# A change to a kernel

A Trainium2 kernel in raw Bass. Each change is traced through the code before it is run; then its result is given, and at the end why.

## The inputs

From the reference program:

~~~python
D_MODEL = 1024
BATCH = 1
SEQ = 256
DEPTH = 1
DEC_BATCH = 8
DEC_SEQ = 1
PAST_LEN = 2048
PAGE_SIZE = 128
A_HEADS = 8
HEAD_DIM = 64
A_WIDTH = A_HEADS * HEAD_DIM
PATTERNS = ((128, 1), (512, 4), (2048, 16))
MAX_WINDOW = 2048
BLOCK = 128
NUM_BUCKETS = 32
MAX_DISTANCE = 2048
SCALE = HEAD_DIM ** -0.5
NEG = -1e30
R_HEADS = 8
R_HEAD = 64
R_WIDTH = R_HEADS * R_HEAD
DECAY_LORA = 64
AAA_LORA = 64
GATE_LORA = 128
GN_EPS = 64e-5
N_RWKV_COLS = 3 * R_WIDTH + DECAY_LORA + AAA_LORA + GATE_LORA
N_IN_COLS = 3 * A_WIDTH + N_RWKV_COLS + 2 * D_MODEL
N_EXPERTS = 32
TOP_K = 4
D_EXPERT = D_MODEL
SWIGLU_LIMIT = 7.0
SWIGLU_ALPHA = 1.702
MOE_BLOCK = 128
RMS_EPS = 1e-6
kernel_name = 'dilated_rwkv7_moe_hybrid_step'
_drawn_inputs = setup_inputs
def setup_inputs(seed: int = 0) -> dict:
    key = jax.random.key(seed)
    ks = iter(jax.random.split(key, 40))
    nrm = lambda shape, scale: jax.random.normal(next(ks), shape, jnp.float32) * scale
    wbuf = min(MAX_WINDOW, PAST_LEN)
    L = DEPTH
    return {
        'x_prompt': nrm((BATCH, SEQ, D_MODEL), 1.0),
        'x_sample': nrm((DEC_BATCH, DEC_SEQ, D_MODEL), 1.0),
        'cache_k': nrm((L, DEC_BATCH, wbuf, A_HEADS, HEAD_DIM), 1.0),
        'cache_v': nrm((L, DEC_BATCH, wbuf, A_HEADS, HEAD_DIM), 1.0),
        'state_wkv': nrm((L, DEC_BATCH, R_HEADS, R_HEAD, R_HEAD), 0.3),
        'state_shift': nrm((L, DEC_BATCH, N_RWKV_COLS), 1.0),
        'rel_bias': nrm((NUM_BUCKETS, A_HEADS), 0.3),
        'ln1': 1.0 + nrm((L, D_MODEL), 0.01),
        'w_in': nrm((L, D_MODEL, N_IN_COLS), D_MODEL ** -0.5),
        'rwkv_mu': jax.random.uniform(next(ks), (L, N_RWKV_COLS), jnp.float32),
        'w0': jax.random.uniform(next(ks), (L, R_WIDTH), jnp.float32, -4.0, 1.0),
        'w_decay_up': nrm((L, DECAY_LORA, R_WIDTH), 0.5 * DECAY_LORA ** -0.5),
        'a0': nrm((L, R_WIDTH), 0.1),
        'w_a_up': nrm((L, AAA_LORA, R_WIDTH), AAA_LORA ** -0.5),
        'w_g_up': nrm((L, GATE_LORA, R_WIDTH), GATE_LORA ** -0.5),
        'k_k': 0.85 + nrm((L, R_WIDTH), 0.05),
        'k_a': 1.0 + nrm((L, R_WIDTH), 0.05),
        'r_k': nrm((L, R_HEADS, R_HEAD), 0.1),
        'gn_w': 1.0 + nrm((L, R_WIDTH), 0.01),
        'gn_b': nrm((L, R_WIDTH), 0.01),
        'w_branch_a': nrm((L, A_WIDTH, D_MODEL), A_WIDTH ** -0.5),
        'w_branch_b': nrm((L, R_WIDTH, D_MODEL), R_WIDTH ** -0.5),
        'w_out': nrm((L, D_MODEL, D_MODEL), D_MODEL ** -0.5),
        'ln2': 1.0 + nrm((L, D_MODEL), 0.01),
        'w_router': nrm((L, D_MODEL, N_EXPERTS), D_MODEL ** -0.5),
        'b_router': nrm((L, N_EXPERTS), 0.01),
        'w_gate_up': nrm((L, N_EXPERTS, D_MODEL, 2 * D_EXPERT), D_MODEL ** -0.5),
        'b_gate_up': nrm((L, N_EXPERTS, 2 * D_EXPERT), 0.01),
        'w_down': nrm((L, N_EXPERTS, D_EXPERT, D_MODEL), D_EXPERT ** -0.5),
        'b_down': nrm((L, N_EXPERTS, D_MODEL), 0.01),
        'ln_f': 1.0 + nrm((D_MODEL,), 0.01),
    }
def setup_inputs(seed=0):
    import zlib
    import numpy as np
    out = dict(_drawn_inputs(seed))
    spreads = {}
    factors = {'ln1': 2.77,
     'gn_w': 21.521,
     'gn_b': 36.812,
     'b_gate_up': 23.156,
     'b_down': 64.0,
     'ln_f': 166.049,
     'ln2': 4.089,
     'b_router': 4.273}
    for name, (base, spread) in spreads.items():
        noise = np.random.default_rng([zlib.crc32(name.encode()), seed]).standard_normal(out[name].shape)
        drawn = base * np.exp(spread * noise) if base else spread * noise
        out[name] = __import__('jax').numpy.asarray(drawn.astype(out[name].dtype))
    for name, factor in factors.items():
        out[name] = (out[name] * factor).astype(out[name].dtype)
    return out
~~~

## The kernel

This version passes the check below. Parts that the changes do not touch are left out, as marked.

~~~python
import concourse.bass as bass
from concourse import mybir
from contextlib import ExitStack
import numpy as np
F32 = mybir.dt.float32
I32 = mybir.dt.int32
ALU = mybir.AluOpType
ACT = mybir.ActivationFunctionType
AX = mybir.AxisListType
D = 1024
S = 256
NB = 8
T = S + NB
ROWS = [128, 128, NB]
NM = len(ROWS)
KD = D // 128
H = 8
# ... lines 18 to 24 left out
NE = 32
FE = 1024
SLOT = 64
OWN = NB
FREE = SLOT - OWN
PASSES = -(-S // FREE)
# ... lines 31 to 38 left out
CONST_NAMES = ["ident", "ones", "head_sum", "head_mean", "lo8", "up8", "up16", "up32", "strict", "incl",
# ... lines 40 to 97 left out
BA, BX, BG, BU, BY = ((1, 2), (3, 4)), 5, 6, 7, 0
GROUPS = [2, 3, 4, 0, 1, 5, 6]
GC = 6
def build(nc, A, O):
# ... lines 102 to 105 left out
    with ExitStack() as ctx:
        def sb(name, n, dt=F32, parts=128):
            return ctx.enter_context(nc.sbuf_tensor(name, [parts, n], dt))
        def sem(name):
            return ctx.enter_context(nc.semaphore(name))
        RING = sb("ring", 24576)
        WORK = sb("work", 28600)
        PS = [ctx.enter_context(nc.psum_tensor(f"ps{b}", [128, 512], F32)) for b in range(8)]
        def view(base, off, *dims):
            n = int(np.prod(dims))
            v = base[:, off:off + n]
            if len(dims) > 1:
                names = "abcd"[:len(dims)]
                v = v.rearrange("p (" + " ".join(names) + ") -> p " + " ".join(names),
                                **{k: d for k, d in zip(names[1:], dims[1:])})
            return v
# ... lines 122 to 127 left out
        C = {n: mats[:, i, :] for i, n in enumerate(CONST_NAMES)}
# ... lines 129 to 179 left out
        WIN = [view(RING, 6144 * i, KD, GC * 128) for i in range(2)]
        vn = view(RING, 0, NM, 512)
        ssb = view(RING, 1536, 2, 384)
        ptb = view(RING, 2304, 2, 384)
        qB = view(RING, 6144, NB, 512)
        own = view(RING, 11776, 512)
        Kb = [view(RING, 18432 + 1536 * i, 3, 512) for i in range(2)]
        kn = view(RING, 21504, NM, 512)
        PROD = [view(RING, 10240, 3, 512), view(RING, 23040, 3, 512)]
        Vb = [view(RING, 3072, 3, 512), view(RING, 4608, 3, 512), Kb[0], view(RING, 6144, 3, 512),
              view(RING, 7680, 3, 512), Kb[1], PROD[0], PROD[1]]
        B3 = view(RING, 12288, H, 384)
        scanY = view(RING, 15360, 4 * NCH, 2 * CH)
        pts = view(RING, 15360, 3, NB, 32)
        pvm = view(RING, 15360 + 768, 2, 512)
        biasS = view(RING, 17408, NKEY)
        s64 = view(RING, 17729, NKEY)
        scs = view(RING, 18050, 3, 64)
        qn = view(RING, 17729, 512)
        X = view(RING, 18432, NM, D)
        XS = view(RING, 18432 + 3072, NM, D)
# ... lines 201 to 207 left out
        arr = [view(RING, 2048 * i, 4, 4, 128) for i in range(10)]
        natV = view(RING, 20480, 2, 512)
        natK = view(RING, 20480 + 1024, 2, 512)
        natC = view(RING, 20480 + 2048, 2, 512)
        natB = view(RING, 20480 + 3072, 2, 512)
        aA, aAT, aL1T, aL2T, aBrk, aBrb, aAuk, aA2, aA2T, aI = arr
        HG = aA2
        AV = view(RING, 2048 * 2, 4, 4, 64)
        TT = view(RING, 0, NCH, 4, 128)
        Zc = view(RING, 2048 * 2, NCH, 4, 64)
        STd = view(RING, 2048 * 3, 4, 4, 128)
        STe = view(RING, 2048 * 9, 4, 4, 128)
        stc = [view(RING, 2048 * 6 + 256 * i, 4, 64) for i in range(NCH)]
        wkvn = view(WORK, 20744 + 5152, 4, 128)
        wa = view(RING, 2048 * 4, 4, D)
        wb = view(WORK, 20744, 4, D)
        wo = view(RING, 0, KD, D)
# ... lines 225 to 270 stand in the diff
        SEM = {}
        def S_(name):
            if name not in SEM:
                SEM[name] = sem(name)
            return SEM[name]
        def take(eng, job):
# ... lines 277 to 280 left out
        def psum(job, *dims, parts=128):
            return view(PS[bank[job]], 0, *dims)[:parts]
        class Chain:
# ... lines 284 to 289 left out
            def free(self, ins, job):
                ins.then_inc(evac[bank[job]], 1)
                self.eng.wait_ge(evac[bank[job]], turn[job])
# ... lines 293 to 302 left out
        def _(sp):
            def load(dst, src, name):
                sp.dma_start(dst, src).then_inc(S_(name), 16)
            def wait_pe(job):
                sp.wait_ge(full[bank[job]], turn[job])
            for m in range(2):
                load(X[:, m, :], A["x_prompt"][0, m * 128:(m + 1) * 128, :], f"ld_x{m}")
            load(X[:NB, 2, :], A["x_sample"][:, 0, :], "ld_x2")
            load(C["ident"], A["c_mats"][:, 0:128], "ld_ident")
# ... lines 312 to 318 stand in the diff
                                ("k_k", P_KK, 4), ("k_a", P_KA, 4), ("gn_w", P_GW, 4), ("gn_b", P_GB, 4)):
                load(par[at:at + n, :], row(name, n), "ld_par")
            load(par[P_RK:P_RK + 4, :], A["r_k"][0].rearrange("(c a) d -> c (a d)", a=2), "ld_par")
            load(ss[:NB, :], A["state_shift"][0], "ld_ss")
            load_win(0, "b")
            load(WORK[:, 128:128 * len(CONST_NAMES)], A["c_mats"][:, 128:], "ld_mats")
            load_win(1)
            load(wlora[0:64, 0, :], A["w_decay_up"][0], "ld_lora")
            load(wlora[64:128, 0, :], A["w_a_up"][0], "ld_lora")
            load(wlora[:, 1, :], A["w_g_up"][0], "ld_lora")
            load(relb[:32, :], A["rel_bias"], "ld_bias")
            load(hot_p[:32], A["c_hot_p"], "ld_bias")
            load(log_p[:H], A["c_log_p"], "ld_bias")
            load(hot_s[:32], A["c_hot_s"], "ld_bias")
            load(log_s[:64], A["c_log_s"], "ld_bias")
# ... lines 334 to 337 left out
            def load_cached(dst, src, b, name):
                for t, n, first, step in cuts:
                    rows = src[0, b, first:first + step * (n - 1) + 1:step].rearrange("s h d -> s (h d)")
                    load(dst[:n, t, :], rows, name)
            def load_new(dst, new, b, name):
                load(dst[96:97, 2, :], new[b:b + 1, 2, :], name)
            def load_v(v):
                load_cached(Vb[v], A["cache_v"], v, f"ld_v{v}")
                load_new(Vb[v], vn, v, f"ld_v{v}")
            sp.wait_ge(S_("kv_zero"), 1)
            for b in range(2):
                load_cached(Kb[b], A["cache_k"], b, f"ld_k{b}")
            after(sp, "kn2")
            for b in range(2):
                load_new(Kb[b], kn, b, f"ld_k{b}")
            for m in range(2):
                sp.dma_start(O["pk"][0, 0, m * 128:(m + 1) * 128].rearrange("s h d -> s (h d)"), kn[:, m, :]).then_inc(S_("st_out"), 16)
            sp.dma_start(O["sk"][0, :, 0].rearrange("b h d -> b (h d)"), kn[:NB, 2, :]).then_inc(S_("st_out"), 16)
            for b in range(2, NB):
                sp.wait_ge(S_("pool_prod"), b - 1)
                load_cached(Kb[b % 2], A["cache_k"], b, f"ld_k{b % 2}")
                load_new(Kb[b % 2], kn, b, f"ld_k{b % 2}")
            after(sp, "vn2")
            load_v(0)
            load_v(1)
            for m in range(2):
                sp.dma_start(O["pv"][0, 0, m * 128:(m + 1) * 128].rearrange("s h d -> s (h d)"), vn[:, m, :]).then_inc(S_("st_out"), 16)
            sp.dma_start(O["sv"][0, :, 0].rearrange("b h d -> b (h d)"), vn[:NB, 2, :]).then_inc(S_("st_out"), 16)
            sp.wait_ge(S_("pool_prod"), NB - 1)
            load_v(2)
            sp.wait_ge(S_("pool_prod"), NB)
            for v in (3, 4, 5):
                load_v(v)
            for v in (6, 7):
                sp.wait_ge(S_("s_red"), v + 1)
                load_v(v)
            wait_pe("s7")
            sp.wait_ge(S_("st_sv"), 32)
            for vh in range(2):
                for b in range(NB):
                    p0 = vh * 64 + b * H
                    load(svec[p0:p0 + H], sv_d[b].rearrange("x (h d) -> h x d", h=H), "ld_svec")
            after(sp, "Rp11")
            load(wa, A["w_branch_a"][0].rearrange("(k p) n -> p k n", p=128), "ld_wa")
            load(wb, A["w_branch_b"][0].rearrange("(k p) n -> p k n", p=128), "ld_wb")
            after(sp, "yt7")
            load(wo, A["w_out"][0].rearrange("(k p) n -> p k n", p=128), "ld_wo")
            sp.wait_ge(S_("ld_ysn"), 16)
# ... lines 386 to 397 stand in the diff
            for g in range(2):
# ... lines 399 to 423 stand in the diff
            def evacuate(job, dst, src, func=ACT.Copy, **kw):
                take(act, job)
                A_.free(nc.scalar.activation(dst, src, func, **kw), job)
            act.wait_ge(S_("eps"), 1)
            for m in range(NM):
                n = ROWS[m]
# ... lines 430 to 432 left out
            for m in range(NM):
                n = ROWS[m]
                A_.ready(nc.scalar.activation(rs1[:n, m:m + 1], sq1[:n, m:m + 1], ACT.Sqrt, bias=eps[:n], scale=1.0 / D), "rms1", m + 1)
# ... lines 436 to 451 left out
            for c in range(4):
# ... lines 453 to 455 left out
                A_(nc.scalar.activation(sgs[:, c, :], psum(job, T)[:, S:T], ACT.Sigmoid, bias=col))
                dst = scanX[:, c * NCH:(c + 1) * NCH, CH:2 * CH]
                A_.free(nc.scalar.activation(dst, psum(job, T)[:, 0:S].rearrange("p (a b) -> p a b", b=CH),
                                             ACT.Sigmoid, bias=col), job)
            for c in range(4):
                evacuate(f"la{c}", aT[:, c, :], psum(f"la{c}", T), ACT.Sigmoid, bias=parT[:, P_A0 + c:P_A0 + c + 1])
# ... lines 462 to 483 left out
            for i in range(NB // 2):
                act.dma_start(qB[:, 2 * i:2 * i + 2], qn_d[2 * i:2 * i + 2].unsqueeze(0).broadcast_to([128, 2, 512])).then_inc(S_(f"ld_qB{i}"), 16)
            act.dma_start(own, A["c_own"]).then_inc(S_("ld_own"), 16)
# ... lines 487 to 551 left out
            evacuate("wkv", wkvn[:64], psum("wkv", 4, 128, parts=64))
            act.dma_start(O["pwkv"][0, 0].rearrange("(c a) v k -> v c a k", a=2),
                          wkvn[:64].rearrange("p c (a k) -> p c a k", a=2)).then_inc(S_("st_wkv"), 16)
# ... lines 555 to 557 left out
            for c in range(4):
                evacuate(f"va{c}", e4w[:, c, :], psum(f"va{c}", T), ACT.Sqrt, bias=gn_eps)
            def rms2(i):
                m = MORDER[i]
                n = ROWS[m]
                after(act, "wo2" if m == 2 else f"wo{m}1")
                A_(nc.scalar.activation(h2[:n, m, :], acc[:n, m, :], ACT.Square, accum_out=sq1[:n, m:m + 1]))
                A_.ready(nc.scalar.activation(rs1[:n, m:m + 1], sq1[:n, m:m + 1], ACT.Sqrt, bias=eps[:n], scale=1.0 / D), "rms2", i + 1)
            def h2_T(m):
                for g in range(2):
                    evacuate(f"ht{m}{g}", h2T[:, 4 * g:4 * g + 4, m * 128:m * 128 + ROWS[m]], psum(f"ht{m}{g}", 4, ROWS[m]))
            rms2(0)
            rms2(1)
            h2_T(2)
            h2_T(0)
            rms2(2)
            h2_T(1)
            act.wait_ge(S_("st_wkv"), 16)
            for i, m in enumerate(MORDER):
                n = ROWS[m]
                act.wait_ge(S_("sel_r"), i + 1)
                A_.ready(nc.scalar.activation(rexp[:n, m, :], lgt[:n, m, 0:NE], ACT.Exp, bias=ngm[:n, m:m + 1]), "r_exp", i + 1)
            act.wait_ge(S_("gate_s_full"), 1)
            for g in range(2):
                nc.scalar.activation(gsT[g * 64:g * 64 + NE], PS[BG][0:NE, 0:NB], ACT.Copy).then_inc(S_("gate_s_out"), 1)
            def gathered(it):
                act.wait_ge(S_("xg_full"), it + 1)
                nc.scalar.activation(xg, PS[BX][:, :], ACT.Copy).then_inc(S_("xg_out"), 1)
            def gathered_T(it):
                act.wait_ge(S_("xgT_full"), it + 1)
                free = lambda t: t.rearrange("p c (h s) -> p c h s", h=2)[:, :, :, OWN:SLOT]
                nc.scalar.activation(free(xgT), free(PS[BX][:, :].rearrange("p (c s) -> p c s", c=4)), ACT.Copy)\
                  .then_inc(S_("xgT_out"), 1)
            for h_ in range(2):
                A_(nc.scalar.activation(xgT[:, :, h_ * SLOT:h_ * SLOT + OWN], h2T[:, 4 * h_:4 * h_ + 4, S:T], ACT.Copy))
# ... lines 593 to 595 left out
            A_(nc.scalar.activation(selgT[0:NE], PS[BX][0:NE, 0:256], ACT.Copy))
            nc.scalar.activation(selgT[64:64 + NE], PS[BX][0:NE, 0:256], ACT.Copy).then_inc(S_("selgT_out"), 1)
            act.wait_ge(S_("npass"), 1)
            nc.scalar.activation(lss[:1], lss[:1], ACT.Copy).then_inc(S_("y_out"), 1)
            passes = act.value_load(npass[0:1, 0:1], min_val=1, max_val=PASSES)
            with act.Fori(0, passes) as p:
                with act.Fori(0, NE) as ex:
                    it = act.snap(p * NE + ex)
                    act.wait_ge(S_("gt"), it + 1)
                    nc.scalar.activation(sg, gt, ACT.Sigmoid, scale=ALPHA).then_inc(S_("sg"), 1)
                    gathered(it + 1)
                    act.wait_ge(S_("selgT_full"), it + 1)
                    nc.scalar.activation(selgT, PS[BY][:, 0:256], ACT.Copy).then_inc(S_("selgT_out"), 1)
                    gathered_T(it + 1)
# ... lines 610 to 616 stand in the diff
            A_.ready(nc.scalar.activation(shift[:NB], accs[64:64 + NB], ACT.Copy), "samp_shift", 1)
            for i, m in enumerate(MORDER):
                n = ROWS[m]
                act.wait_ge(S_("acc_done"), i + 1)
                A_(nc.scalar.activation(h2[:n, m, :], acc[:n, m, :], ACT.Square, accum_out=sq1[:n, m:m + 1]))
                A_.ready(nc.scalar.activation(rs1[:n, m:m + 1], sq1[:n, m:m + 1], ACT.Sqrt, bias=eps[:n], scale=1.0 / D), "rms3", i + 1)
# ... lines 623 to 628 left out
        def _(pool):
# ... lines 630 to 638 left out
            pool.dma_start(B3[:, :, 128:384], bass.AP(bvec_d.tensor, 127, [[NREL - 1, 128], [128 * NREL, H], [1, 256]])).then_inc(S_("ld_B3"), 16)
            pool.dma_start(B3[:, :, 0:128], bass.AP(bvec_d.tensor, 255, [[NREL - 1, 128], [128 * NREL, H], [1, 128]])).then_inc(S_("ld_B3"), 16)
# ... lines 641 to 648 left out
            sw = A["state_wkv"][0].rearrange("b h v k -> (b h) v k")
# ... lines 650 to 683 left out
        def _(dve):
# ... lines 685 to 726 left out
            src, dst = scanX, scanY
            for i, reach in enumerate((1, 2, 4, 8, 16)):
                ins = tt(dst[:, :, CH:2 * CH], src[:, :, CH:2 * CH], src[:, :, CH - reach:2 * CH - reach], ALU.add)
                V.ready(ins, "scan_done", 1) if i == 4 else V(ins)
                src, dst = dst, src
# ... lines 732 to 775 left out
            def reduce_b(b):
                dve.wait_ge(S_("pool_prod"), b + 1)
                src = PROD[b % 2].rearrange("p t (h d) -> p t h d", h=H)
# ... lines 779 to 884 left out
            def transfer(c):
# ... lines 886 to 891 left out
                else:
                    V.ready(v.tensor_copy(stc[0], Zc[:, 0]), "state", 1)
                    dve.sem_inc(evac[bank[job]], 1)
# ... lines 895 to 920 left out
            for c in range(4):
# ... lines 922 to 926 left out
                V.ready(tt(y, y, gT_[:, c, :], ALU.mult), "obT", c + 1)
            for d in range(KD):
                merge("mb", 1, d)
                V.ready(tt(mixT[:, d, :], sgT[:, d, :], sgT[:, KD + d, :], ALU.add), "mix", d + 1)
            for t, value in ((lgt, BIG), (posx, 0.0), (yS, 0.0), (thr, 1.0), (gsamp, 0.0), (accs, 0.0)):
                V(v.memset(t, value))
            V.ready(v.memset(selgT, 0.0), "moe_zero", 1)
            def residual(m):
                n = ROWS[m]
                a = lambda g: acc[:n, m, g * 512:(g + 1) * 512]
                if m == 2:
                    take(dve, "wo2")
                    for j in range(4):
                        ins = tt(a(j % 2), PS[bank["wo2"]][32 * j:32 * j + n, :], a(j % 2), ALU.add)
                        V.free(ins, "wo2") if j == 3 else V(ins)
                else:
                    for g in range(2):
                        take(dve, f"wo{m}{g}")
                        V.free(tt(a(g), psum(f"wo{m}{g}", 512, parts=n), a(g), ALU.add), f"wo{m}{g}")
            def norm2(i):
# ... lines 947 to 950 left out
                V.ready(v.scalar_tensor_tensor(h2[:n, m, :], acc[:n, m, :], rs1[:n, m:m + 1], ln2b[:n], ALU.mult, ALU.mult),
                        "h2", i + 1)
            def route(i):
                m = MORDER[i]
                n = ROWS[m]
                take(dve, f"ro{m}")
                V.free(tt(lgt[:n, m, 0:NE], psum(f"ro{m}", NE, parts=n), brow_r[:n], ALU.add), f"ro{m}")
                V(v.max(max8[:n, m, :], lgt[:n, m, :]))
                V(v.match_replace(rep[:n, m, :], max8[:n, m, :], lgt[:n, m, :], NEG))
                V(v.tensor_scalar(ngm[:n, m:m + 1], max8[:n, m, 4:5], -1.0, None, ALU.mult))
                V.ready(v.tensor_scalar(selr[:n, m, :], rep[:n, m, 0:NE], NEG, None, ALU.is_equal), "sel_r", i + 1)
# ... lines 962 to 968 stand in the diff
            def gates(i):
                m = MORDER[i]
                n = ROWS[m]
                dve.wait_ge(S_("r_exp"), i + 1)
                V(tt(gate[:n, m, :], rexp[:n, m, :], selr[:n, m, :], ALU.mult))
                V(v.tensor_reduce(gsum[:n, m:m + 1], gate[:n, m, :], AX.X, ALU.add))
                V(v.reciprocal(gsum[:n, m:m + 1], gsum[:n, m:m + 1]))
                V.ready(v.tensor_scalar(gate[:n, m, :], gate[:n, m, :], gsum[:n, m:m + 1], None, ALU.mult), "gate", i + 1)
# ... lines 977 to 984 left out
            for q in (0, 64):
                V(v.tensor_copy(gsamp[q:q + NB, 0:NE], PS[BG][q:q + NB, 64:64 + NE]))
            take(dve, "rk")
            for m in range(2):
                V(v.scalar_tensor_tensor(posx[:, m, 0:NE], psum("rk", 3, NE)[:, m, :], 1.0, selr[:, m, :], ALU.add, ALU.mult))
            for m in range(2):
                ins = v.tensor_scalar(sel[:, m, :], C["slots"][:, 0:SLOT], posx[:, m, 0:1], None, ALU.is_equal)
                V.ready(ins, "sel", 1) if m == 1 else V(ins)
            V.free(v.tensor_reduce(mcount, psum("rk", 3, NE)[:, 2, :], AX.X, ALU.max), "rk")
            for b in range(1, PASSES):
# ... lines 995 to 997 left out
            chosen = C["quad"][0:3 * NE, 32:32 + NE + 1]
            V.ready(v.tensor_scalar(pick[0:2 * NE], C["ones"][0:2 * NE, 0:SLOT], chosen[0:2 * NE, 0:1], None, ALU.mult), "pick", 1)
            gates(1)
            gates(2)
            for b in range(1, PASSES):
                V(v.tensor_scalar(posx[:, :, b * NE:(b + 1) * NE], posx[:, :, 0:NE], float(-FREE * b), None, ALU.add))
            dve.wait_ge(S_("samp_bias"), 1)
            V(v.tensor_copy(accs[0:NB], PS[BY][0:NB, :]))
            V.ready(v.tensor_copy(accs[64:64 + NB], PS[BY][64:64 + NB, :]), "samp_out", 1)
            passes = dve.value_load(npass[0:1, 0:1], min_val=1, max_val=PASSES)
# ... lines 1008 to 1014 stand in the diff
                        v.tensor_scalar(sel[:, m, :], C["slots"][:, 0:SLOT], posx[:, m, bass.ds(it + 1, 1)], None,
                                        ALU.is_equal).then_inc(S_("sel_next"), 1)
                    dve.wait_ge(S_("gt"), it + 1)
                    dve.wait_ge(S_("up"), it + 1)
                    v.scalar_tensor_tensor(up, up, 1.0, gt, ALU.add, ALU.mult).then_inc(S_("upgt"), 1)
                    dve.wait_ge(S_("upgt"), it + 1)
                    dve.wait_ge(S_("sg"), it + 1)
                    tt(up, up, sg, ALU.mult).then_inc(S_("act"), 1)
                    for m in range(2):
                        v.tensor_scalar(selg[:, m, :], C["slots"], posx[:, m, bass.ds(it, 1)],
                                        gate[:, m, bass.ds(ex, 1)], ALU.is_equal, ALU.mult).then_inc(S_("selg"), 1)
                    v.tensor_scalar(pick[0:2 * NE], C["ones"][0:2 * NE, 0:SLOT], chosen[0:2 * NE, bass.ds(ex + 1, 1)], None,
                                    ALU.mult).then_inc(S_("pick"), 1)
                    dve.wait_ge(S_("y_out"), it + 2)
                    dve.wait_ge(S_("samp_out"), it + 1)
                    v.scalar_tensor_tensor(accs, yS, gsamp[:, bass.ds(it, 1)], accs, ALU.mult, ALU.add).then_inc(S_("samp_out"), 1)
            last = dve.snap(passes * NE)
            def finished(i, m):
                for g in range(2):
# ... lines 1034 to 1039 stand in the diff
                V(v.reciprocal(rs1[:n, m:m + 1], rs1[:n, m:m + 1]))
                v.scalar_tensor_tensor(acc[:n, m, :], acc[:n, m, :], rs1[:n, m:m + 1], lnfb[:n], ALU.mult, ALU.mult)\
                 .then_inc(S_("y"), 1)
            dve.wait_ge(S_("samp_out"), last + 1)
            dve.wait_ge(S_("samp_shift"), 1)
            finished(0, 2)
# ... lines 1046 to 1051 left out
        def _(pe):
# ... lines 1053 to 1058 left out
            def transposes(job, pieces, width, parts=128):
                give(job)
                for n, src in enumerate(pieces):
                    rows = src.shape[0]
                    last = nc.tensor.transpose(PS[bank[job]][:parts, n * width:n * width + rows], src, C["ident"][:rows, :rows])
# ... lines 1064 to 1069 left out
            for m in range(NM):
                pe.wait_ge(S_("xs"), m + 1)
                for g in range(2):
                    transposes(f"hT{m}{g}", [XS[:ROWS[m], m, (4 * g + c) * 128:(4 * g + c + 1) * 128] for c in range(4)], ROWS[m])
            after(pe, "hT20", "hT21")
            def project(*groups):
                for g in groups:
# ... lines 1077 to 1083 stand in the diff
                        give(job)
                        for k in range(KD):
                            last = mm(psum(job, T), WIN[gi % 2][:, k, j * 128:(j + 1) * 128], hT[:, k, :], start=k == 0, stop=k == KD - 1)
                        done(last, job)
            project(2, 3, 4)
            pe.wait_ge(S_("ld_mats"), 16)
# ... lines 1090 to 1099 left out
            for k, lo, hi, w, src in (("lw", 0, 64, 0, 12), ("la", 64, 128, 0, 12), ("lg", 0, 128, 1, 13)):
                for c in range(4):
                    give(f"{k}{c}")
                    done(mm(psum(f"{k}{c}", T), wlora[lo:hi, w, c * 128:(c + 1) * 128], xr[lo:hi, src, :], start=True, stop=True), f"{k}{c}")
            project(1)
            pe.wait_ge(S_("kk_sq"), 1)
            for c in range(4):
                give(f"nk{c}")
                done(mm(psum(f"nk{c}", T), C["head_sum"], bT[:, c, :], start=True, stop=True), f"nk{c}")
            def natural(name, at):
                for m in range(NM):
                    transposes(f"{name}{m}", [qkvT[:, at + c, m * 128:m * 128 + ROWS[m]] for c in range(4)], 128, ROWS[m])
# ... lines 1112 to 1202 left out
            def prod(lhs, rhs):
                return lambda out, g, m, pr, hh: mm(out, lhs[:, g, hh, :], rhs[:, g, hh, :], start=True, stop=True)
# ... lines 1205 to 1298 left out
            pe.sem_inc(S_("unit_used"), 3)
# ... lines 1300 to 1302 left out
            for c in range(4):
                pe.wait_ge(S_("y_sq"), c + 1)
                give(f"va{c}")
                done(mm(psum(f"va{c}", T), C["head_mean"], e4w[:, c, :], start=True, stop=True), f"va{c}")
            pe.wait_ge(S_("ld_wb"), 16)
            for c in range(4):
                pe.wait_ge(S_("obT"), c + 1)
                for d in range(KD):
# ... lines 1311 to 1316 left out
            def out_projection(m, g):
                job = f"wo{m}{g}"
                give(job)
                for k in range(KD):
                    last = mm(psum(job, 512), mixT[:, k, m * 128:m * 128 + 128],
                              wo[:, k, g * 512:(g + 1) * 512], start=k == 0, stop=k == KD - 1)
# ... lines 1323 to 1330 left out
            def logits(m):
# ... lines 1332 to 1334 left out
                for k in range(KD):
                    last = mm(psum(f"ro{m}", NE, parts=n), h2T[:, k, m * 128:m * 128 + n], wr[:, k, :], start=k == 0, stop=k == KD - 1)
                done(last, f"ro{m}")
            give("wo2")
            for k in range(4):
                pe.wait_ge(S_("mix"), 2 * k + 2)
                for j in range(4):
                    kk, g = 2 * k + j // 2, j % 2
                    last = mm(PS[bank["wo2"]][32 * j:32 * j + NB, :], mixT[:, kk, S:T], wo[:, kk, g * 512:(g + 1) * 512],
# ... lines 1344 to 1350 stand in the diff
            out_projection(1, 0)
            h2_T(1)
            out_projection(1, 1)
            pe.wait_ge(S_("ld_router"), 32)
            logits(2)
            logits(0)
            after(pe, "wo10", "wo11")
            pe.sem_inc(S_("unit_used"), 2)
# ... lines 1359 to 1362 left out
            pe.wait_ge(S_("gate"), 1)
            bank_free(BG)
            nc.tensor.transpose(PS[BG][0:NE, 0:NB], gate[:NB, 2, :], C["ident"][:NB, :NB])
            for g in range(2):
                last = mm(PS[BG][g * 64:g * 64 + 64, 64:64 + NE], C["idstack"][0:NB, 0:64], gate[:NB, 2, :], start=True, stop=True)
# ... lines 1368 to 1371 left out
            mm(rk[:, 0, :], C["before"], selr[:, 0, :], start=True, stop=False)
            mm(rk[:, 1, :], C["ones"], selr[:, 0, :], start=False, stop=False)
            mm(rk[:, 2, :], C["ones"], selr[:, 0, :], start=False, stop=False)
            pe.wait_ge(S_("sel_r"), 3)
            mm(rk[:, 1, :], C["before"], selr[:, 1, :], start=False, stop=False)
            done(mm(rk[:, 2, :], C["ones"], selr[:, 1, :], start=False, stop=True), "rk")
            pe.wait_ge(S_("moe_zero"), 1)
            for m in range(2):
                for g in range(2):
                    bank_free(BA[m][g])
                    q = slice(g * 64, g * 64 + 64)
                    mm(PS[BA[m][g]][:, :], selgT[q, m * 128:(m + 1) * 128], WORK[q, 0:512], start=True, stop=False)
            def gather(sem_name, count):
                pe.wait_ge(S_(sem_name), count)
                for m in range(2):
                    for g in range(2):
                        last = mm(PS[BX][g * 64:g * 64 + 64, :], sel[:, m, :], h2[:, m, g * 512:(g + 1) * 512],
                                  start=m == 0, stop=m == 1)
                last.then_inc(S_("xg_full"), 1)
            def gather_T(it):
                pe.wait_ge(S_("xg_out"), it + 1)
                for c in range(4):
                    last = nc.tensor.transpose(PS[BX][:, c * 128:(c + 1) * 128], half(xg, c // 2, c % 2), C["ident"])
                last.then_inc(S_("xgT_full"), 1)
            def bias(i, count):
                pe.wait_ge(S_("pick"), count)
                for g in range(2):
                    q = slice(i * NE, (i + 1) * NE)
                    mm(PS[(BG, BU)[i]][g * 64:g * 64 + 64, :], pick[q, :], ebias[q, g * 512:(g + 1) * 512], start=True, stop=False)
            bank_free(BX)
            gather("sel", 1)
            bank_free(BU)
            pe.wait_ge(S_("ld_ebias"), 32)
            bias(0, 1)
            bias(1, 1)
            gather_T(0)
            pe.wait_ge(S_("gate_s_out"), 2)
            pe.wait_ge(S_("ld_bdown"), 32)
            bank_free(BY)
            for g in range(2):
                q = slice(g * 64, g * 64 + NE)
                last = mm(PS[BY][g * 64:g * 64 + NB, :], gsT[q], yS[q, :], start=True, stop=True)
            last.then_inc(S_("samp_bias"), 1)
            pe.wait_ge(S_("gate"), 3)
            pe.wait_ge(S_("xgT_out"), 1)
            for m in range(2):
                last = nc.tensor.transpose(PS[BX][0:NE, m * 128:(m + 1) * 128], gate[:, m, :], C["ident"])
            last.then_inc(S_("gateT_full"), 1)
            def combine(it):
                pe.wait_ge(S_("selgT_out"), it + 1)
                pe.wait_ge(S_("y_out"), it + 1)
                for m in range(2):
                    for g in range(2):
                        q = slice(g * 64, g * 64 + 64)
# ... lines 1426 to 1473 stand in the diff
            for m in range(2):
                for g in range(2):
                    q = slice(g * 64, g * 64 + 64)
                    last = mm(PS[BA[m][g]][:, :], selgT[q, m * 128:(m + 1) * 128], yS[q, :], start=False, stop=True)
                last.then_inc(S_("cmb_full"), 1)
_INS = ["x_prompt", "x_sample", "cache_k", "cache_v", "state_wkv", "state_shift", "rel_bias", "ln1", "w_in", "rwkv_mu",
        "w0", "w_decay_up", "a0", "w_a_up", "w_g_up", "k_k", "k_a", "r_k", "gn_w", "gn_b", "w_branch_a", "w_branch_b",
        "w_out", "ln2", "w_router", "b_router", "w_gate_up", "b_gate_up", "w_down", "b_down", "ln_f"]
_OUTS = [("yp", (1, S, D)), ("ys", (NB, 1, D)), ("pk", (1, 1, S, H, E64)), ("pv", (1, 1, S, H, E64)),
         ("pwkv", (1, 1, H, E64, E64)), ("pshift", (1, 1, RC)), ("sk", (1, NB, 1, H, E64)), ("sv", (1, NB, 1, H, E64)),
         ("swkv", (1, NB, H, E64, E64)), ("sshift", (1, NB, RC))]
def kernel(**inputs):
# ... lines 1486 to 1488 left out
    arrays = {f"in_{n}": np.ascontiguousarray(inputs[n]) for n in _INS}
    arrays.update({f"in_{n}": a for n, a in shape_constants().items()})
    A = {n[3:]: nc.dram_tensor(n, a.shape, mybir.dt.from_np(a.dtype), kind="ExternalInput").ap() for n, a in arrays.items()}
    O = {n: nc.dram_tensor(f"out_{n}", shape, F32, kind="ExternalOutput").ap() for n, shape in _OUTS}
    build(nc, A, O)
    r = run_bass_kernel_spmd(nc, [arrays], core_ids=[0])
    return tuple(r.results[0][f"out_{n}"] for n, _ in _OUTS)
~~~

## The check

Each version is built for the chip and then run in the instruction-level simulator with its race detector on. The run must end, and the outputs must be finite and agree with the reference within bounds. A version can fail by a data race, a semaphore race, a deadlock, NaN or inf, wrong values, a read of memory that it has not written, or a refusal by the build. The simulator fills memory that was never written with NaN and refuses most reads of bytes that still belong to an earlier tile.

## Change 1, to the kernel above

~~~diff
--- before.py
+++ after.py
@@ -225,46 +225,51 @@
         YT = view(WORK, 20744 + 6176, 4, T)
         e4w = view(WORK, 20744 + 4096, 4, T)
         dtmp = view(WORK, 20744 + 5152, 4, 4, 64)
-        UNIT = [view(RING, 4096 * u, 4096) for u in (5, 4, 3, 2, 0, 1)]
+        UNIT = [view(RING, 4096 * 5, 4096), view(RING, 4096 * 4, 4096), view(RING, 4096 * 3, 4096), view(RING, 4096 * 2, 4096),
+                view(WORK, 13256, 4096), view(WORK, 24504, 4096), view(RING, 0, 4096), view(RING, 4096, 4096)]
         acc = view(WORK, 2792, NM, D)
         ebias = view(WORK, 5960, FE)
         gsamp = view(WORK, 6984, PASSES * NE)
-        accs = view(WORK, 6984 + PASSES * NE, 512)
-        shift = view(WORK, 6984 + PASSES * NE + 512, 512)
-        wr = view(WORK, 8008, KD, NE)
-        brow_r = view(WORK, 9288, NE)
+        accs = view(WORK, 7144, 512)
+        shift = view(WORK, 7656, 512)
+        lnfb = view(WORK, 8168, D)
+        wr = view(WORK, 9192, KD, NE)
+        brow_r = view(WORK, 9448, NE)
         h2 = view(WORK, 10184, NM, D)
-        ln2b = view(WORK, 13880, D)
-        lnfb = view(WORK, 13880 + 1024, D)
         h2T = view(WORK, 17576, KD, T)
-        mo = [19688]
-        def moe_small(*dims):
-            t = view(WORK, mo[0], *dims)
-            mo[0] += int(np.prod(dims))
-            return t
-        posx = moe_small(2, PASSES * NE + 1)
-        gate = moe_small(NM, NE)
-        selr = moe_small(NM, NE)
-        lgt = moe_small(NM, NE + 4)
-        rep = moe_small(NM, NE + 4)
-        max8 = moe_small(NM, 8)
-        ngm = moe_small(NM)
-        gsum = moe_small(NM)
-        assert mo[0] <= 20744
-        mo[0] = 20744
-        rexp = moe_small(NM, NE)
-        sel = moe_small(2, SLOT)
-        selg = moe_small(2, 128)
-        pick = moe_small(SLOT)
-        xg = moe_small(512)
-        xgT = moe_small(4, 128)
-        gt = moe_small(512)
-        up = moe_small(512)
-        sg = moe_small(512)
-        actT = moe_small(4, 128)
-        yS = moe_small(512)
-        selgT = moe_small(256)
-        gsT = moe_small(NB)
+        ln2b = view(WORK, 20448, D)
+        def places(at, end):
+            where = [at]
+            def place(*dims):
+                t = view(WORK, where[0], *dims)
+                where[0] += int(np.prod(dims))
+                assert where[0] <= end
+                return t
+            return place
+        place = places(9480, 10184)
+        rexp = place(NM, NE)
+        sel = place(2, SLOT)
+        selgT = place(256)
+        pick = place(SLOT)
+        gsT = place(NB)
+        place = places(19688, 20448)
+        posx = place(2, PASSES * NE + 1)
+        gate = place(NM, NE)
+        selr = place(NM, NE)
+        lgt = place(NM, NE + 4)
+        rep = place(NM, NE + 4)
+        max8 = place(NM, 8)
+        ngm = place(NM)
+        gsum = place(NM)
+        place = places(20448, 24504)
+        gt = place(512)
+        up = place(512)
+        sg = place(512)
+        xg = place(512)
+        xgT = place(4, 128)
+        actT = place(4, 128)
+        yS = place(512)
+        selg = place(2, 128)
         npass = sb("npass", 1, I32)
         full = [sem(f"bank{b}_full") for b in range(8)]
         evac = [sem(f"bank{b}_evacuated") for b in range(8)]
@@ -312,7 +317,7 @@
             def load_win(i, part=""):
                 c0, n = {"": (0, 768), "a": (0, 384), "b": (384, 384)}[part]
                 src = A["w_in"][0, :, GROUPS[i] * 768 + c0:GROUPS[i] * 768 + c0 + n].rearrange("(k p) n -> p k n", p=128)
-                load(WIN[i % 2][:, :, c0:c0 + n], src, f"ld_win{i}{part}")
+                load(WIN[i % 2][:, :, c0:c0 + n], src, f"ld_win0{part}" if part else f"ld_win_{i % 2}")
             load_win(0, "a")
             row = lambda name, n: A[name].rearrange("l (c p) -> (l c) p", p=128)
             for name, at, n in (("ln1", P_LN1, 8), ("rwkv_mu", P_MU, CR), ("w0", P_W0, 4), ("a0", P_A0, 4),
@@ -386,12 +391,11 @@
             for m in range(2):
                 load(acc[:, m, :], A["x_prompt"][0, m * 128:(m + 1) * 128, :], "ld_acc")
             load(acc[:NB, 2, :], A["x_sample"][:, 0, :], "ld_acc")
-            sp.wait_ge(S_("obT"), 1)
-            load(ln2b, A["ln2"].broadcast_to([128, D]), "ld_ln")
-            load(lnfb, A["ln_f"].unsqueeze(0).broadcast_to([128, D]), "ld_ln")
             sp.wait_ge(S_("mix"), KD)
+            load(ln2b, A["ln2"].broadcast_to([128, D]), "ld_ln2")
             load(wr.rearrange("p (u j) e -> p u j e", j=2), A["w_router"][0].rearrange("(u p j) e -> p u j e", p=128, j=2), "ld_router")
             load(brow_r, A["b_router"].broadcast_to([128, NE]), "ld_router")
+            load(lnfb, A["ln_f"].unsqueeze(0).broadcast_to([128, D]), "ld_lnf")
             for i in range(2):
                 load(ebias[i * NE:(i + 1) * NE, :], A["b_gate_up"][0, :, i * FE:(i + 1) * FE], "ld_ebias")
             sp.wait_ge(S_("moe_zero"), 1)
@@ -399,25 +403,26 @@
                 load(yS[g * 64:g * 64 + NE, :], A["b_down"][0, :, g * 512:(g + 1) * 512], "ld_bdown")
             wgu = A["w_gate_up"][0]
             wdn = A["w_down"][0]
-            def load_expert(ex, free):
-                for u in range(4):
-                    free(u + 1)
-                    sp.dma_start(UNIT[u], wgu[bass.ds(ex, 1), u * 256:(u + 1) * 256, :].rearrange("a (p j) n -> p (a j n)", j=2))\
-                      .then_inc(S_(f"ld_u{u}"), 16)
-                for u in range(2):
-                    free(4 + u + 1)
-                    sp.dma_start(UNIT[4 + u], wdn[bass.ds(ex, 1), u * 512:(u + 1) * 512, :].rearrange("a (p j) n -> p (a j n)", j=4))\
-                      .then_inc(S_(f"ld_u{4 + u}"), 16)
-            load_expert(0, lambda n: sp.wait_ge(S_("unit_used"), n))
-            with sp.Fori(1, NE) as ex:
-                load_expert(ex, lambda n: sp.wait_ge(S_("unit_used"), ex * 6 + n))
+            def load_experts(first, it):
+                for j in range(4):
+                    for u in range(6):
+                        n = 6 * j + u
+                        sp.wait_ge(S_("unit_used"), it * 6 + n + 1)
+                        if u < 4:
+                            src = wgu[bass.ds(first + j, 1), u * 256:(u + 1) * 256, :].rearrange("a (p j) n -> p (a j n)", j=2)
+                        else:
+                            src = wdn[bass.ds(first + j, 1), (u - 4) * 512:(u - 3) * 512, :].rearrange("a (p j) n -> p (a j n)", j=4)
+                        sp.dma_start(UNIT[n % 8], src).then_inc(S_(f"ld_u{n % 8}"), 16)
+            with sp.Fori(0, NE // 4) as q:
+                first = sp.snap(q * 4)
+                load_experts(first, first)
             sp.wait_ge(S_("npass"), 1)
             passes = sp.value_load(npass[0:1, 0:1], min_val=1, max_val=PASSES)
             with sp.If(passes > 1):
                 with sp.Fori(1, passes) as p:
-                    with sp.Fori(0, NE) as ex:
-                        it = sp.snap(p * NE + ex)
-                        load_expert(ex, lambda n: sp.wait_ge(S_("unit_used"), it * 6 + n))
+                    with sp.Fori(0, NE // 4) as q:
+                        first = sp.snap(q * 4)
+                        load_experts(first, sp.snap(p * NE + first))
         @block.scalar
         def _(act):
             A_ = Chain(act, "act_step")
@@ -610,7 +615,7 @@
                     act.wait_ge(S_("actT_full"), it + 1)
                     nc.scalar.activation(actT, PS[BG][:, :].rearrange("p (c s) -> p c s", c=4), ACT.Copy).then_inc(S_("actT_out"), 1)
                     act.wait_ge(S_("samp_out"), it + 1)
-                    act.wait_ge(S_("unit_used"), it * 6 + 12)
+                    act.wait_ge(S_("unit_used"), it * 6 + 14)
                     nc.scalar.activation(yS, PS[BY][:, :], ACT.Copy).then_inc(S_("y_out"), 1)
             last = act.snap(passes * NE)
             act.wait_ge(S_("samp_out"), last + 1)
@@ -962,7 +967,7 @@
             dve.wait_ge(S_("ld_acc"), 48)
             residual(2)
             residual(0)
-            dve.wait_ge(S_("ld_ln"), 32)
+            dve.wait_ge(S_("ld_ln2"), 16)
             norm2(0)
             norm2(1)
             residual(1)
@@ -1008,7 +1013,7 @@
             with dve.Fori(0, passes) as p:
                 with dve.Fori(0, NE) as ex:
                     it = dve.snap(p * NE + ex)
-                    dve.wait_ge(S_("unit_used"), it * 6 + 10)
+                    dve.wait_ge(S_("unit_used"), it * 6 + 12)
                     v.tensor_scalar(gt, PS[BG][:, :], LIMIT, None, ALU.min).then_inc(S_("gt"), 1)
                     v.tensor_scalar(up, PS[BU][:, :], LIMIT, -LIMIT, ALU.min, ALU.max).then_inc(S_("up"), 1)
                     for m in range(2):
@@ -1034,6 +1039,7 @@
                     a = acc[:ROWS[m], m, g * 512:(g + 1) * 512]
                     ins = tt(a, PS[BA[m][g]][:, :] if m < 2 else (accs, shift)[g][:NB], a, ALU.add)
                     V.ready(ins, "acc_done", i + 1) if g else V(ins)
+            dve.wait_ge(S_("ld_lnf"), 16)
             def norm3(i, m):
                 n = ROWS[m]
                 dve.wait_ge(S_("rms3"), i + 1)
@@ -1077,7 +1083,7 @@
                     gi = GROUPS.index(g)
                     for j in range(GC):
                         if gi and j == 0:
-                            pe.wait_ge(S_(f"ld_win{gi}"), 16)
+                            pe.wait_ge(S_(f"ld_win_{gi % 2}"), 16 * ((gi + 1) // 2))
                         elif gi == 0 and j % 3 == 0:
                             pe.wait_ge(S_("ld_win0" + "ab"[j // 3]), 16)
                         job = f"pr{g * GC + j}"
@@ -1344,7 +1350,7 @@
                               start=k == 0, stop=k == 3)
             done(last, "wo2")
             after(pe, "ma7", "mb7")
-            pe.sem_inc(S_("unit_used"), 1)
+            pe.sem_inc(S_("unit_used"), 3)
             for g in range(2):
                 out_projection(0, g)
             h2_T(0)
@@ -1426,48 +1432,51 @@
                         mm(PS[BA[m][g]][:, :], selgT[q, m * 128:(m + 1) * 128], yS[q, :], start=False, stop=False)
             pe.wait_ge(S_("npass"), 1)
             passes = pe.value_load(npass[0:1, 0:1], min_val=1, max_val=PASSES)
+            def expert(j, it, turn4):
+                pe.wait_ge(S_("xgT_out"), it + 1)
+                for k in range(KD):
+                    n, w0 = 6 * j + k // 2, (k % 2) * 2048
+                    if k % 2 == 0:
+                        pe.wait_ge(S_(f"ld_u{n % 8}"), turn4 * 48 + 16 * (n // 8 + 1))
+                    h_, c_ = k // 4, k % 4
+                    lhs = xgT[:, c_, h_ * 64:h_ * 64 + 64]
+                    for bnk, base in ((BG, 0), (BU, 1024)):
+                        for g in range(2):
+                            last = mm(PS[bnk][g * 64:g * 64 + 64, :], lhs,
+                                      UNIT[n % 8][:, w0 + base + g * 512:w0 + base + (g + 1) * 512], start=False, stop=k == KD - 1)
+                    if k % 2:
+                        last.then_inc(S_("unit_used"), 1)
+                combine(it)
+                gather("sel_next", it * 2 + 2)
+                pe.wait_ge(S_("selg"), it * 2 + 2)
+                for m in range(2):
+                    last = nc.tensor.transpose(PS[BY][:, m * 128:(m + 1) * 128], selg[:, m, :], C["ident"])
+                last.then_inc(S_("selgT_full"), 1)
+                gather_T(it + 1)
+                pe.wait_ge(S_("act"), it + 1)
+                for c in range(4):
+                    last = nc.tensor.transpose(PS[BG][:, c * 128:(c + 1) * 128], up[:, c:512:4], C["ident"])
+                last.then_inc(S_("actT_full"), 1)
+                bias(1, it + 2)
+                pe.wait_ge(S_("selgT_out"), it + 2)
+                pe.wait_ge(S_("actT_out"), it + 1)
+                bias(0, it + 2)
+                for k in range(KD):
+                    n = 6 * j + 4 + k // 4
+                    if k % 4 == 0:
+                        pe.wait_ge(S_(f"ld_u{n % 8}"), turn4 * 48 + 16 * (n // 8 + 1))
+                    h_, c_ = k // 4, k % 4
+                    lhs = actT[:, c_, h_ * 64:h_ * 64 + 64]
+                    for g in range(2):
+                        w0 = (k % 4) * 1024 + g * 512
+                        last = mm(PS[BY][g * 64:g * 64 + 64, :], lhs, UNIT[n % 8][:, w0:w0 + 512], start=k == 0, stop=k == KD - 1)
+                    if k % 4 == 3:
+                        last.then_inc(S_("unit_used"), 1)
             with pe.Fori(0, passes) as p:
-                with pe.Fori(0, NE) as ex:
-                    it = pe.snap(p * NE + ex)
-                    pe.wait_ge(S_("xgT_out"), it + 1)
-                    for k in range(KD):
-                        u, w0 = k // 2, (k % 2) * 2048
-                        if k % 2 == 0:
-                            pe.wait_ge(S_(f"ld_u{u}"), it * 16 + 16)
-                        h_, c_ = k // 4, k % 4
-                        lhs = xgT[:, c_, h_ * 64:h_ * 64 + 64]
-                        for bnk, base in ((BG, 0), (BU, 1024)):
-                            for g in range(2):
-                                last = mm(PS[bnk][g * 64:g * 64 + 64, :], lhs,
-                                          UNIT[u][:, w0 + base + g * 512:w0 + base + (g + 1) * 512], start=False, stop=k == KD - 1)
-                        if k % 2:
-                            last.then_inc(S_("unit_used"), 1)
-                    combine(it)
-                    gather("sel_next", it * 2 + 2)
-                    pe.wait_ge(S_("selg"), it * 2 + 2)
-                    for m in range(2):
-                        last = nc.tensor.transpose(PS[BY][:, m * 128:(m + 1) * 128], selg[:, m, :], C["ident"])
-                    last.then_inc(S_("selgT_full"), 1)
-                    gather_T(it + 1)
-                    pe.wait_ge(S_("act"), it + 1)
-                    for c in range(4):
-                        last = nc.tensor.transpose(PS[BG][:, c * 128:(c + 1) * 128], up[:, c:512:4], C["ident"])
-                    last.then_inc(S_("actT_full"), 1)
-                    bias(1, it + 2)
-                    pe.wait_ge(S_("selgT_out"), it + 2)
-                    pe.wait_ge(S_("actT_out"), it + 1)
-                    bias(0, it + 2)
-                    for k in range(KD):
-                        u = 4 + k // 4
-                        if k % 4 == 0:
-                            pe.wait_ge(S_(f"ld_u{u}"), it * 16 + 16)
-                        h_, c_ = k // 4, k % 4
-                        lhs = actT[:, c_, h_ * 64:h_ * 64 + 64]
-                        for g in range(2):
-                            w0 = (k % 4) * 1024 + g * 512
-                            last = mm(PS[BY][g * 64:g * 64 + 64, :], lhs, UNIT[u][:, w0:w0 + 512], start=k == 0, stop=k == KD - 1)
-                        if k % 4 == 3:
-                            last.then_inc(S_("unit_used"), 1)
+                with pe.Fori(0, NE // 4) as q:
+                    turn4 = pe.snap(p * (NE // 4) + q)
+                    for j in range(4):
+                        expert(j, pe.snap(turn4 * 4 + j), turn4)
             end = pe.snap(passes * NE)
             pe.wait_ge(S_("selgT_out"), end + 1)
             pe.wait_ge(S_("y_out"), end + 1)
~~~

### Trace

1. Hunks in order.
- Views: UNIT goes from six slots to eight, two of them in WORK (13256, 24504). lnfb, wr, brow_r, ln2b, rexp, sel, selgT, pick, gsT, gt through selg move.
- load_win: groups 1 to 6 share `ld_win_0` and `ld_win_1`.
- SP: `ld_ln` splits into `ld_ln2` and `ld_lnf`, both after mix = 8, and the `obT` wait goes.
- SP: `load_experts` streams 24 units over 8 slots.
- ACT waits `it*6 + 14`; DVE waits `it*6 + 12`, `ld_ln2`, `ld_lnf`.
- PE: new `ld_win` counts, `sem_inc` 3 instead of 1, and the expert body unrolled by four.

2. Layout in columns of WORK (28600). PASSES = ceil(256/56) = 5, so gsamp is 160.
- acc 2792-5864, ebias 5960-6984, gsamp to 7144, accs to 7656, shift to 8168, lnfb to 9192, wr to 9448, brow_r to 9480.
- rexp to 9576, sel to 9704, selgT to 9960, pick to 10024, gsT to 10032; limit 10184.
- h2 10184-13256, UNIT[4] 13256-17352, h2T 17576-19688.
- posx to 20010, gate 20106, selr 20202, lgt 20310, rep 20418, max8 20442, ngm 20445, gsum 20448; limit 20448, which the assert allows.
- gt to 20960, up 21472, sg 21984, xg 22496, xgT 23008, actT 23520, yS 24032, selg 24288; UNIT[5] 24504-28600.
The only overlap among the new buffers is ln2b (20448-21472) with gt and up. DVE reads ln2b in norm2 and itself writes gt and up only in the later expert loop, with its chained steps between. RING and WORK keep their sizes.

3. Window semaphores. Groups 1, 3, 5 put 16, 32, 48 on `ld_win_1`; PE waits 16*((gi+1)//2) = 16, 32, 48. Groups 2, 4, 6 do the same on `ld_win_0`: 3//2 = 1, 5//2 = 2, 7//2 = 3. Group 0 keeps `ld_win0a` and `ld_win0b`. The counts agree. The window-reuse waits on SP stand in left-out lines, untouched by the change.

4. Unit credits. PE gives 3 (printed earlier), then 3 after ma7 and mb7, then 2 after wo10 and wo11: 8 for 8 slots. SP waits `it*6 + n + 1`.
- q = 0: n = 0, 1, 2 need 1 to 3 (RING from 12288); n = 3, 4, 5 need 4 to 6 (wa, and the two WORK slots); n = 6, 7 need 7 and 8, the wo halves at RING 0 and 4096.
- n = 8 needs 9: eight credits plus the first use of slot 0.
- q = 7, n = 23: 168 + 24 = 192 = 8 + 184 uses, so unit 183 is used and it shared that slot.
Reuse is exact.

5. Load counts. Each slot gets three loads per four experts, 48. PE waits `turn4*48 + 16*(n//8 + 1)`: n = 0 needs 16, n = 8 needs 32, n = 16 needs 48, and the next turn's n = 0 needs 64. In pass 1 turn4 starts at 8, so 384 + 16, matching 24 earlier loads. A slot's next load starts only after PE used the previous one, so two loads of one semaphore never overlap.

6. Consumer counts. Expert it has finished gate-up at 8 + 6*it + 4 = 6*it + 12, DVE's value, and down at 6*it + 14, ACT's value. The last trip, it = 159 with five passes, gives 968. The body keeps its old order of combine, gather, transposes and biases, and `first + j` reaches at most 31. No cycle appears: the loads for unit 6 wait for wo10 and wo11, which need no expert weight.

7. Are the moved loads late enough? ln2b covers part of wb (20744-24840). mix = 8 comes after the last mb merge, hence after all reads of wb. lnfb, wr and brow_r now start after mix too. yS is zeroed by DVE after mix and loaded after `moe_zero`. lnfb is read in norm3 behind `ld_lnf` 16. The writers precede the readers. mixT's view is left out, so its place relative to UNIT[4] is not judged.

8. What else lies in 24504-28600? wb to 24840, e4w 24840-25896, dtmp 25896-26920, YT 26920-27976, and `wkvn = view(WORK, 20744 + 5152, 4, 128)`, 25896-26408. wb is finished at mb7, and e4w and YT feed the norm and branch work ahead of that merge. wkvn is different: its last reader is a DMA.

9. Who orders that DMA against UNIT[5]? ACT evacuates `wkv`, then issues `act.dma_start(O["pwkv"]..., wkvn[:64]...)` with `then_inc(S_("st_wkv"), 16)`. The only printed wait is `act.wait_ge(S_("st_wkv"), 16)`, after `h2_T(1)` and before r_exp. The write to UNIT[5] waits for unit_used 6, which `after(pe, "ma7", "mb7")` and `sem_inc(..., 3)` give, before `out_projection(0, g)`.
Could ACT's wait come earlier in the chain? `rms2(2)` before it needs wo10 and wo11, which PE issues after that increment. So the wait is downstream of the release.

10. Does an indirect chain close it? mb7 needs obT, whose variance job `va` ACT evacuates after issuing the store. That orders the issue only. The Trainium skill's DMA page says engines consume descriptors asynchronously and that the completion semaphore is what orders dependent transfers; issuing order is no substitute. SP's printed waits (Rp11, yt7, `ld_ysn`, mix, `moe_zero`, `unit_used`) contain none for `st_wkv`. The old slots were all in RING and the old small tiles ended at 25136, below 25896, so this store needed no earlier wait then. A wait in left-out lines 555-557 or in another left-out part would close it; none is printed.

11. Remaining places. UNIT[4] covers old ln2b and lnfb plus 15928-17352, whose earlier owners are left out. Matmul operands from WORK are ordinary SBUF reads. New semaphores (`ld_u6`, `ld_u7`, `ld_ln2`, `ld_lnf`) are outnumbered by the removed ones.

12. Weighing. Counts, slots and views check out. The open place is the UNIT[5] load over partitions 0-63 of wkvn, columns 25896-26408, against the pwkv store's read with no printed ordering. In time the store would usually finish first, so values would likely be right, but a race detector judges order. The forecast is a data race there; a left-out wait is the main way to a pass.

Verdict before the run: it fails with a data race (chance of passing: 36 in 100).

### Result

The version failed with a data race.

~~~text
RaceCondition: Single-core race (core 0)
WRITE(work) without proper synchronization with prior op READ(work) that updates st_wkv to 16, but this WRITE only waited on st_wkv >= 0. Both are SDMA packets (numbered per (queue, engine) ring, over the whole run, in the order their producers registered them): prior is packets on HWDGE queue of Activation (qActDynamicHW) engines 0,1,2,3,4,5,6,7,8,9,10,11,12,13,14,15 (#8 on engine 0); current is packets on HWDGE queue of SP (qSPDynamicHW) engines 0,1,2,3,4,5,6,7,8,9,10,11,12,13,14,15 (#136 on engine 0): different DMA queues, and nothing but a waited semaphore orders packets across queues. Rem [cut]
Prior Instruction I-1156 : ACT DMACopy wait:S[bank0_evacuated]>=30 out=[dt.float32@out_pwkv_set:[[64, 64], [4096, 8], [1, 64]]] in=[dt.float32@work_set+25896:[[28600, 64], [64, 8], [1, 64]]] queue=qActDynamicHW mode=Copy oob_is_err=True cce_op=AluOpType.bypass single_packet=False ant_dge_precooked=False  update:S[st_wkv]+=16
Current Instruction I-264 :  SP DMACopy out=[dt.float32@work_set+24504:[[28600, 128], [1, 4096]], R64[SP_bcreg0_lo:SP_bcreg0_hi]] in=[dt.float32@in_w_down_set:R[SP_tmp_262][[4096, 128], [1, 4096]], R64[SP_bcreg0_lo:SP_bcreg0_hi]] queue=qSPDynamicHW mode=Copy oob_is_err=True cce_op=AluOpType.bypass single_packet=False ant_dge_precooked=True  update:S[ld_u5]+=16
~~~

## Trying a fix

Step 9 found this race: I-1156 is the ACT store of `wkvn` at work+25896 that updates `st_wkv`, and I-264 is SP's load of `UNIT[5]` at work+24504. The new slot set it off; SP must wait for `st_wkv` 16 before its first load there.

~~~diff
--- before.py
+++ after.py
@@ -404,4 +404,5 @@
             wgu = A["w_gate_up"][0]
             wdn = A["w_down"][0]
+            sp.wait_ge(S_("st_wkv"), 16)
             def load_experts(first, it):
                 for j in range(4):
~~~

SP now passes `st_wkv` 16 before any expert load, so every packet of the pwkv store has finished reading `wkvn` when `UNIT[5]` is written. ACT issues that store before the `va` evacuations, and SP has already passed `mix` at KD, so no cycle arises. No count or space changes. The main risk is another reader or writer from left-out lines in the columns of the two WORK slots, which this race could have hidden. A pass is likelier than not. Chance of passing: 76 in 100.

The patched version passed the check.

The pass confirms that the missing order on `st_wkv` was the fault and that no second one lay behind it in the simulator; the patched version was not run on a chip. The wait cures it: `UNIT[5]` is written only after the store has landed. It stands ahead of the whole stream, so units 0 to 4 are held as well. The same wait just before `n` = 5 would free those five.

## Why change 1 failed

The message and the Trainium skill's DMA page give the deciding rule: between DMAs on different queues, only a waited completion semaphore gives order. Before change 1, no expert load or expert tile touched the columns of `wkvn`, so ACT's late wait did no harm. A chip is exposed too: `pwkv` could receive weights, though how often was not run.

The trace in hindsight. The forecast was right, by the real cause. Steps 8 to 10 decided it. Step 11 is incomplete in "`UNIT[4]` covers old ln2b and lnfb plus 15928-17352": it also covers 13256-13880, since 624 + 1024 + 1024 + 1424 = 4096. Its list of new semaphores also omits `ld_win_0` and `ld_win_1`; six new against seven removed (`ld_win1` to `ld_win6` and `ld_ln`) still bears out "outnumbered". In step 7, "lnfb, wr and brow_r now start after mix too" is new for lnfb alone: wr and brow_r were loaded after mix before the change. The hedge in step 10 about left-out lines 555-557 is settled: the message shows no wait on `st_wkv` ahead of the load. Steps 3 and 11 left window reuse and `UNIT[4]`'s earlier owners to left-out lines; the patched version, which keeps both, met no fault there. The timing remark in step 12 was a guess.

To carry over. When prefetch slots move into memory that other tiles used, list every DMA that still reads or writes the old tiles and check that the first write to the slot comes after a waited completion semaphore that covers that DMA, with the wait made by the writer's own queue or by an engine that it waits for, and not only after compute that follows the DMA's issue. Within one ring, a later packet's write already comes after an earlier packet's read.
